# A change to a kernel

A Trainium2 kernel in raw Bass. Each change is traced through the code before it is run; then its result is given, and at the end why.

## The inputs

From the reference program:

~~~python
D_MODEL = 1024
BATCH = 1
SEQ = 512
DEPTH = 1
GDN_HEADS = 4
GDN_HEAD_DIM = 128
GDN_WIDTH = GDN_HEADS * GDN_HEAD_DIM
CONV_WIDTH = 4
CHUNK = 64
SWA_HEADS = 8
SWA_HEAD_DIM = 64
SWA_WIDTH = SWA_HEADS * SWA_HEAD_DIM
DILATED_CONFIGS = ((128, 1), (512, 4), (2048, 16))
BAND_BLOCK = 128
MIX_WIDTH = GDN_WIDTH + SWA_WIDTH
IN_SIZES = (3 * GDN_WIDTH, GDN_WIDTH, GDN_HEADS, GDN_HEADS, SWA_WIDTH, SWA_WIDTH, SWA_WIDTH)
IN_COLS = sum(IN_SIZES)
IN_SPLITS = tuple(int(c) for c in np.cumsum(IN_SIZES)[:-1])
D_FF = 2816
FFN_CONV_WIDTH = 3
RMS_EPS = 1e-6
L2_EPS = 1e-6
SSM_GROUP = 16
SSM_STATE = 64
SSM_WIDTH = D_MODEL // 2
SSM_GROUPS = SSM_WIDTH // SSM_GROUP
HEAD_DIM = 64
N_HEADS = D_MODEL // HEAD_DIM
N_KV = N_HEADS // 4
HPG = N_HEADS // N_KV
ATTN_WIDTH = N_HEADS * HEAD_DIM
KV_WIDTH = N_KV * HEAD_DIM
CMP_BLOCK = 32
CMP_STRIDE = 16
CMP_HIDDEN = 4 * HEAD_DIM
SLC_BLOCK = 64
SLC_TOPK = 16
WINDOW = 512
Q_CHUNK = 64
FORCED_SCORE = 1e4
N_GROUPS = 4
EPS = 1e-6
def setup_inputs(seed=0):
    out = dict(first_inputs(seed))
    for name, value in second_inputs(seed + 1).items():
        if name != "x":
            out[name + "_2"] = value
    return out
def setup_inputs(seed=0):
    import zlib
    import numpy as np
    out = dict(_drawn_inputs(seed))
    spreads = {}
    factors = {'ln1': 2.932,
     'gdn_norm': 5.278,
     'ln2': 3.687,
     'ada_b_2': 3.891,
     'norm1_g_2': 8.0,
     'ssm_lam_re_2': 8.0,
     'ssm_lam_im_2': 5.3,
     'ssm_log_dt_2': 5.835,
     'ssm_b_re_2': 7.019,
     'ssm_b_im_2': 7.405,
     'ssm_c_re_2': 8.0,
     'ssm_c_im_2': 7.351,
     'nsa_cmp_pos_2': 8.0,
     'norm2_g_2': 3.656,
     'moe_b_group_2': 8.0,
     'moe_b_expert_2': 8.0,
     'final_g_2': 2.786}
    for name, (base, spread) in spreads.items():
        noise = np.random.default_rng([zlib.crc32(name.encode()), seed]).standard_normal(out[name].shape)
        drawn = base * np.exp(spread * noise) if base else spread * noise
        out[name] = __import__('jax').numpy.asarray(drawn.astype(out[name].dtype))
    for name, factor in factors.items():
        out[name] = (out[name] * factor).astype(out[name].dtype)
    return out
~~~

## The kernel

This version passes the check below. Parts that the changes do not touch are left out, as marked.

~~~python
import math
from contextlib import ExitStack
import numpy as np
import concourse.bass as bass
from concourse import mybir
F32 = mybir.dt.float32
ALU = mybir.AluOpType
ACT = mybir.ActivationFunctionType
AX = mybir.AxisListType.X
NEG = -1e30
U32 = mybir.dt.uint32
F32R = mybir.dt.float32r
NSLOT = 4
NEXP = 32
NDYN = 7
NBLK = NEXP + NDYN
SKIP = 8192.0
SLOT = 4096
ARENA = 52900
BASE = 40612
def layout(items):
    at, n = {}, 0
    for name, *shape in items:
        w = int(np.prod(shape))
        at[name] = (n, shape)
        n += w
    return at, n
CONST_ITEMS = [("ident", 128), ("ones", 128), ("triU", 128), ("blk", 128), ("m1", 128), ("mb", 5, 128),
               ("ndist", 512), ("lnc", 512), ("cb", 512), ("cmpm", 4, 32), ("valid", 4), ("iota32", 32),
               ("iota16", 16), ("iota", 128), ("triS", 128), ("tokv", 2, 8), ("pid", 1)]
COLS_ITEMS = [("ln1", 8), ("ln2", 8), ("n1", 8), ("n2", 8), ("cqkv", 4, 12), ("gdn", 1), ("fconv", 3, 22),
# ... lines 32 to 34 left out
CONST_AT, CONST_N = layout(CONST_ITEMS)
COLS_AT, COLS_N = layout(COLS_ITEMS)
def shape_constants():
# ... lines 38 to 40 left out
    def level(b):
        row, col = i[None, :], i[:, None]
        return (row // (2 * b) == col // (2 * b)) & (row // b % 2 == 1) & (col // b % 2 == 0)
# ... lines 44 to 46 left out
    dist = 128 * off + i[:, None] - np.tile(i, 4)[None, :]
# ... lines 48 to 56 left out
    c["iota32"] = np.tile(np.arange(32), (128, 1))
    c["iota16"] = np.tile(np.arange(16), (128, 1))
    c["iota"] = np.tile(i, (128, 1))
# ... lines 60 to 65 left out
    def __init__(self, e, sem):
        self.e, self.sem, self.n, self.seen, self.load = e, sem, 0, {}, 0.0
    def wait(self, *toks):
        for t in toks:
            if t is None:
                continue
            if isinstance(t, list):
                self.wait(*t)
                continue
            sem, v = t
            if v > self.seen.get(sem.name, 0):
                self.e.wait_ge(sem, v)
                self.seen[sem.name] = v
    def mark(self, ins):
        ins.then_inc(self.sem, 1)
        self.n += 1
        return (self.sem, self.n)
    def last(self):
        return (self.sem, self.n) if self.n else None
    def __call__(self, fn, *toks):
        self.wait(*toks, self.last())
        return self.mark(fn(self.e))
def program(nc, I, out, dbg=None, stop=None):
    ctx = ExitStack()
    def sem(name):
        return ctx.enter_context(nc.semaphore(name))
    with ctx:
        M = ctx.enter_context(nc.sbuf_tensor("arena", [128, BASE], F32))
        PS = ctx.enter_context(nc.psum_tensor("banks", [128, 8, 512], F32))
        V = Engine(nc.vector, sem("s_v"))
        A = Engine(nc.scalar, sem("s_a"))
        G = Engine(nc.gpsimd, sem("s_g"))
        PE = Engine(nc.tensor, sem("s_pe"))
        SY = Engine(nc.sync, sem("s_sy"))
        compute = [V, A, G, PE]
        xs_d = nc.dram_tensor("xs_rows", (512, 1024), F32, kind="Internal").ap()
        xb_d = nc.dram_tensor("x_rows", (512, 1024), F32, kind="Internal").ap()
        y_d = nc.dram_tensor("y_rows", (1024, 1024), F32, kind="Internal").ap()
# ... lines 104 to 106 left out
        def open_upper(name, shape, dtype):
            own = ExitStack()
            t = own.enter_context(nc.sbuf_tensor(f"{name}{len(kept)}", shape, dtype))
            kept.append(name)
            upper.append(own)
            return t
        kept = []
        parts = {}
        def open_hx():
            parts["hx"] = open_upper("hx", [128, 2, 8, 512], F32R)
        def open_units():
            parts["u"] = open_upper("units", [128, 4, 2, 512], F32R)
            parts["free"] = [None] * 4
            parts["at"] = 0
        def open_plain(at):
            ext["at"] = at
            ext["tensor"] = open_upper("plain", [128, ARENA - at], F32)
        def close_upper(n=1):
            for _ in range(n):
                upper.pop().close()
        ctx.callback(lambda: close_upper(len(upper)))
        HX_END = BASE + 8192
        open_hx()
        open_units()
        def alloc(*shape):
            n = int(np.prod(shape))
            if top[0] < BASE < top[0] + n:
                top[0] = ext["at"]
            o = top[0]
            top[0] += n
            assert top[0] <= ARENA, top[0]
            return view(o, *shape)
        def view(o, *shape):
            n = int(np.prod(shape))
            if o < BASE:
                assert o + n <= BASE, (o, n)
                ap = M[:, o:o + n]
            else:
                ap = ext["tensor"][:, o - ext["at"]:o - ext["at"] + n]
            if len(shape) == 2:
                ap = ap.rearrange("p (a b) -> p a b", a=shape[0])
            elif len(shape) == 3:
                ap = ap.rearrange("p (a b c) -> p a b c", a=shape[0], b=shape[1])
            return ap
        def bc(ap, *shape):
            return ap.to_broadcast([128, *shape])
# ... lines 153 to 155 left out
        def take():
            for _ in range(8):
                b = bank_at[0]
                bank_at[0] = (b + 1) % 8
                if not bank_held[b]:
                    bank_held[b] = True
                    PE.wait(bank_free[b])
                    return b, PS[:, b, :]
            raise RuntimeError("banks")
        def give(b, *toks):
            bank_held[b] = False
            bank_free[b] = list(toks)
# ... lines 168 to 171 left out
        ring_free = [[] for _ in range(NSLOT)]
        ring_at = [0]
        def stream(src):
            s = next(x % NSLOT for x in range(ring_at[0], ring_at[0] + NSLOT) if ring_free[x % NSLOT] is not None)
            ring_at[0] = (s + 1) % NSLOT
            SY.wait(ring_free[s])
            ring_free[s] = None
            n = src.shape[-1]
            nc.sync.dma_start(ring[s][:, 0:n], src).then_inc(ring_sem[s], 16)
            ring_n[s] += 16
            return s, ring[s], (ring_sem[s], ring_n[s])
        def stream_rows(rows, offset, done, *toks):
            s = next(x % NSLOT for x in range(ring_at[0], ring_at[0] + NSLOT) if ring_free[x % NSLOT] is not None)
            ring_at[0] = (s + 1) % NSLOT
            G.wait(ring_free[s], *toks)
            ring_free[s] = None
            nc.gpsimd.indirect_dma_start(out=ring[s], out_offset=None, in_=rows, in_offset=offset,
                                            bounds_check=NEXP * 128 - 1, oob_is_err=False).then_inc(done, 16)
            return s, ring[s]
        def unload(s, tok):
            ring_free[s] = [tok]
        def reserve(slots, *engines):
            for s in slots:
                for e in engines:
                    e.wait(ring_free[s])
                ring_free[s] = None
            return slots[0] * SLOT
        def give_back(slots, *toks):
            for s in slots:
                ring_free[s] = list(toks)
        dma_n = [0]
        def fetch(dst, src, *toks):
            s = sem(f"s_d{dma_n[0]}")
            dma_n[0] += 1
            A.wait(*toks)
            nc.scalar.dma_start(dst, src).then_inc(s, 16)
            return (s, 16)
        stores = []
        def store(dst, src, *toks):
            s = sem(f"s_o{len(stores)}")
            SY.wait(*toks)
            nc.sync.dma_start(dst, src).then_inc(s, 16)
            stores.append((s, 16))
        def fence():
            toks = [e.last() for e in compute]
            for e in compute:
                e.wait(*toks)
        def dump(name, ap, *toks):
            if dbg is not None and name in dbg:
                if len(ap.shape) == 3:
                    ap = ap.rearrange("p a b -> p (a b)")
                store(dbg[name], ap, *toks, *[e.last() for e in compute])
                for e in compute:
                    e.wait(stores[-1])
        def pick(cost_v, cost_a):
            if V.load + cost_v <= A.load + cost_a:
                V.load += cost_v
                return V
            A.load += cost_a
            return A
# ... lines 232 to 244 left out
        def group(o, pairs):
            n = len(pairs)
            for k, (l, r) in enumerate(pairs):
                ins = nc.tensor.matmul(o, l, r, start=(k == 0), stop=(k == n - 1))
            return ins
        def tp(o, i, rows=128):
            return nc.tensor.transpose(o, i, ident[0:rows, 0:rows])
        cst = alloc(CONST_N)
        col = alloc(COLS_N)
        def part(base, at, name):
            o, shape = at[name]
            ap = base[:, o:o + int(np.prod(shape))]
            if len(shape) == 2:
                ap = ap.rearrange("p (a b) -> p a b", a=shape[0])
            if len(shape) == 3:
                ap = ap.rearrange("p (a b c) -> p a b c", a=shape[0], b=shape[1])
            return ap
        K = {n: part(cst, CONST_AT, n) for n, *_ in CONST_ITEMS}
        C = {n: part(col, COLS_AT, n) for n, *_ in COLS_ITEMS}
# ... lines 264 to 275 left out
        def rstd(r, ss, width, eps, *toks):
            n = r.shape[-1]
            m, q = rs_tmp[:, 0:n], rs_tmp[:, 16:16 + n]
            t = V(lambda e: e.tensor_scalar(m, ss, 1.0 / width, eps, ALU.mult, ALU.add), *toks)
            t = A(lambda e: e.activation(r, m, ACT.Sqrt), t)
            V(lambda e: e.reciprocal(r, r), t)
            V(lambda e: e.tensor_tensor(q, r, r, ALU.mult))
            V(lambda e: e.tensor_tensor(q, q, m, ALU.mult))
            V(lambda e: e.tensor_scalar(q, q, -0.5, 1.5, ALU.mult, ALU.add))
            return V(lambda e: e.tensor_tensor(r, r, q, ALU.mult))
        def row_rstd(x, junk, ss, r, tx):
            tx = tx if isinstance(tx, list) and len(tx) == 4 else [tx] * 4
            for t in (0, 2, 1, 3):
                if t % 2:
                    tv = V(lambda e: e.tensor_tensor_reduce(junk[1], x[:, t, :], x[:, t, :], 1.0, 0.0, ALU.mult,
                                                            ALU.add, ss[:, t:t + 1]), tx[t])
                else:
                    ta = A(lambda e: e.activation(junk[0], x[:, t, :], ACT.Square, accum_out=ss[:, t:t + 1]), tx[t])
            return rstd(r, ss, 1024.0, 1e-6, ta, tv)
        def to_fm(src, dst, nf, tok, scale=None, bias=None, at=0):
# ... lines 296 to 307 left out
        def to_hx(src, tok, scale, bias=None, tmps=None):
            H = parts["hx"]
# ... lines 310 to 336 left out
        def split(src, tok, eng):
            i = parts["at"]
            parts["at"] = (i + 1) % 4
            hi, lo = parts["u"][:, i, 0, :], parts["u"][:, i, 1, :]
            t = A(lambda e: e.activation(hi, src, ACT.Copy), tok, parts["free"][i])
            return hi, lo, eng(lambda e: e.tensor_tensor(lo, src, hi.bitcast(F32), ALU.subtract), t), i
        later = []
        def flush():
            while later:
                later.pop(0)()
        def gemm4(w, tw, act, nk, tokens, banks=None, first=True, last=True, weng=(V, V)):
            if banks is None:
                while sum(bank_held) > 4:
# ... lines 350 to 372 left out
        def of_hx(tok):
            H = parts["hx"]
            return lambda k: (H[:, 0, k, :], H[:, 1, k, :], tok, None)
        def of_tiles(src, tok, eng=None):
            return lambda k: split(src[:, k, :], tok, eng or G)
        def hx_group(o, q, small_w):
            H = parts["hx"]
            return group(o, [(H[:, m, k, q].bitcast(F32), small_w[:, k, :]) for k in range(8) for m in range(2)])
        x_v = lambda name: I[name].rearrange("(t p) d -> p t d", p=128)
        pbase = top[0]
# ... lines 383 to 405 left out
        th = to_hx(x, tr, C["ln1"])
        def gemm_fm(w, tw, rhs, nk, nsub, trhs, width=512):
            for s in range(nsub):
                b, p = take()
                PE.wait(tw, trhs)
                ins = group(p, [(w[:, k, s * 128:(s + 1) * 128], rhs[:, k, :]) for k in range(nk)])
                yield s, b, p, PE.mark(ins)
        def w8(r, n=512):
            return r[:, 0:8 * n].rearrange("p (k n) -> p k n", k=8)
        def padded(dst, s, p, tm):
            for half in range(2):
                rows = slice(64 * half, 64 * half + 64)
                t = evac(dst[rows, 2 * s + half, :], p[rows, :], tm, eng=V)
            return t
        def zero_halves(dst, n):
            for half in range(2):
                rows = slice(64 - 64 * half, 128 - 64 * half)
                t = G(lambda e: e.memset(dst[rows].rearrange("p (a b) n -> p a b n", b=2)[:, :, half, :], 0.0))
            return t
# ... lines 425 to 428 left out
        def conv_qkv(f, b, p, tm):
            pd, ac = pad[f % 2], acc[f % 2]
            t = A(lambda e: e.activation(pd[:, 3:515], p, ACT.Copy), tm, tpad.get(f - 2))
            give(b, t)
            for j in range(4):
                wj = C["cqkv"][:, j, f:f + 1]
                if j == 0:
                    t = V(lambda e: e.tensor_scalar(ac, pd[:, 0:512], wj, None, ALU.mult), t, tacc[f % 2])
                else:
                    t = V(lambda e: e.scalar_tensor_tensor(ac, pd[:, j:j + 512], wj, ac, ALU.mult, ALU.add))
            tpad[f] = t
            tacc[f % 2] = A(lambda e: e.activation(cT[:, f, :], ac, ACT.Silu), t)
# ... lines 441 to 447 left out
        sl, r, tw = stream(I["w_in"][3])
        banks, tm, ts = gemm4(w8(r), tw, act_h, 8, True)
# ... lines 450 to 461 left out
        sl, r, tw = stream(I["w_in"][6])
        banks, tm, ts = gemm4(w8(r), tw, act_h, 8, True)
# ... lines 464 to 477 left out
        def run(*parts):
            parts = [p if isinstance(p, tuple) else (p, 1.0) for p in parts]
            due = [0.0] * len(parts)
            live = [True] * len(parts)
            while any(live):
                for n, (g_, rate) in enumerate(parts):
                    due[n] += rate if any(l for m, l in enumerate(live) if m != n) else 1.0
                    while live[n] and due[n] >= 1.0:
                        due[n] -= 1.0
                        live[n] = next(g_, g_) is not g_
        def attention(heads, tables, scratch, finish):
            P = [view(scratch + 512 * i, 512) for i in range(4)]
            T = [view(scratch + 2048 + 512 * i, 512) for i in range(3)]
# ... lines 491 to 543 left out
        def swa_table(h):
            return tabs[h % 2], V(lambda e: e.scalar_tensor_tensor(
                tabs[h % 2], K["ndist"], float(2.0 ** -(h + 1)), K["lnc"], ALU.mult, ALU.add))
        def swa_finish(h, o, den, tok):
            t = V(lambda e: e.reciprocal(rden[:, h % 2, :], den), tok)
            return V(lambda e: e.tensor_tensor(yb[:, :, h * 64:(h + 1) * 64], o,
                                               bc(rden[:, h % 2, :].unsqueeze(2), 4, 64), ALU.mult), tok, t)
# ... lines 551 to 556 left out
        to_fm(yb, yT, 4, V.last(), at=4)
# ... lines 558 to 562 left out
        AT, XT, X = view(o_c, 4, 512), view(o_c + 2048, 4, 512), view(o_c + 4096, 4, 512)
# ... lines 564 to 568 left out
        Y, U, O = view(o_q, 4, 512), view(o_q + 2048, 4, 512), view(o_q + 4096, 4, 512)
        KT, BT, QT, DT = alloc(4, 512), alloc(4, 512), alloc(4, 512), alloc(4, 512)
        Vb, Ke, Kd = alloc(4, 512), alloc(4, 512), yT[:, 0:4, :]
        PT, WT = BT, QT
# ... lines 573 to 597 left out
        ins = nc.tensor.matmul(p[:, 16:32], K["blk"], g[:, 1, :], start=True, stop=True)
# ... lines 599 to 649 left out
        for t in range(4):
            R, E = hv(Y[:, t, :]), hv(U[:, t, :])
# ... lines 652 to 734 left out
        S, vn = X[:, 0, :], X[:, 1, :]
# ... lines 736 to 789 left out
            def add(n, t, b, p, tm):
                dst = resid[:, t, n * 512:(n + 1) * 512]
                if scale is not None:
                    V(lambda e: e.tensor_tensor(p, p, scale[:, n * 512:(n + 1) * 512], ALU.mult), tm)
                give(b, V(lambda e: e.tensor_tensor(dst, dst, p, ALU.add), tm))
# ... lines 795 to 812 left out
        def normed(x, xs, gain, bias, tmps, *toks):
            A.wait(*toks)
            V.wait(*toks)
            tr = row_rstd(x, [xs[:, 0, :], xs[:, 1, :]], ss, r4, V.last())
            done = []
            for t in range(4):
                eng = G if t % 2 else V
                done.append(eng(lambda e: e.tensor_scalar(xs[:, t, :], x[:, t, :], r4[:, t:t + 1], None, ALU.mult), tr))
            return to_hx(xs, done, gain, bias, tmps)
# ... lines 822 to 832 left out
        def modulation(c):
            sl, r, tw = stream(I["ada"][c])
            ac, w = ada_acc[c % 2], w8(r)
            V(lambda e: e.tensor_scalar(ac, w[:, 0, :], cs[:, 0:1], None, ALU.mult), tw, t_cs, t_ada.get(c - 2))
            for k in range(1, 8):
                t = V(lambda e: e.scalar_tensor_tensor(ac, w[:, k, :], cs[:, k:k + 1], ac, ALU.mult, ALU.add))
            unload(sl, t)
            return lambda: mod_sum(c, ac, t)
        def mod_sum(c, ac, t):
            b, p = take()
            PE.wait(t)
            for s in range(4):
                ins = nc.tensor.matmul(p[:, s:s + 1], ac[:, s * 128:(s + 1) * 128], ones[:, 0:1], start=True, stop=True)
            t_ada[c] = PE.mark(ins)
            give(b, V(lambda e: e.tensor_tensor(mod[:, 4 * c:4 * c + 4], p[:, 0:4], C["adab"][:, 4 * c:4 * c + 4],
                                                ALU.add), t_ada[c]))
# ... lines 849 to 929 left out
        def project(chunk, tokens, put):
            sl, r, tw = stream(I["w_in2"][chunk])
            banks, tm, ts = gemm4(w8(r), tw, act_h, 8, tokens)
            unload(sl, ts)
            later.extend([lambda s=s, b=banks[s], tm=tm: give(b[0], put(s, b[1], tm)) for s in range(4)])
# ... lines 935 to 938 left out
        def put_c(s, p, tm):
            dst = (kc2, vc2)[s // 2]
            t = None
            for half in range(2):
                gg_ = 2 * (s % 2) + half
                src = p[64 * half:64 * half + 64, :]
                t = A(lambda e: e.activation(dst[0:64, gg_, :], src, ACT.Copy), tm, t)
                t = V(lambda e: e.tensor_copy(dst[64:128, gg_, 0:511], src[:, 1:512]), t)
            return t
        project(2, False, put_c)
        zero_halves(kTs, 8)
        project(3, False, lambda s, p, tm: padded(kTs, s, p, tm))
        project(4, True, lambda s, p, tm: evac(vsw[:, s, :], p, tm))
        project(5, False, lambda s, p, tm: evac(uT[:, s, :], p, tm))
        b, p = take()
        for t in range(4):
# ... lines 955 to 969 left out
        for kv in range(2):
            sl, r, tw = stream(I["cmp_w1"][kv])
            w = r[:, :].rearrange("p (k n) -> p k n", k=16)
            src = (kc2, vc2)[kv]
            PE.wait(tw, V.last(), A.last())
            for hh in range(2):
                b, p = take()
# ... lines 977 to 987 left out
                give(b, ta, tb)
            unload(sl, PE.last())
            b, p = take()
            PE.wait(ta)
# ... lines 992 to 1013 left out
        qv = lambda h: qT[64 * (h // 4 % 2):64 * (h // 4 % 2) + 64, 4 * (h // 8) + h % 4, :]
        cp = [view(pbase + 2048 + 512 * i, 16, 32) for i in range(2)]
        cpt = [view(pbase + 3072 + 512 * i, 512) for i in range(2)]
        gv = gates.rearrange("p t (b h) -> p t b h", b=3)
        for t in range(4):
            S_ = cp[t % 2]
# ... lines 1020 to 1036 left out
            V(lambda e: e.tensor_reduce(mx, S_, AX, ALU.max))
            tv = V(lambda e: e.tensor_tensor(S_, S_, bc(mx.unsqueeze(2), 16, 32), ALU.subtract))
            ta = A(lambda e: e.activation(Sf, Sf, ACT.Exp, scale=0.125), tv)
            V(lambda e: e.reduce_sum(dn, S_, AX), ta)
# ... lines 1041 to 1047 left out
            give(b, te)
            bs = [take(), take()]
            PE.wait(te)
            for gi in range(4):
                ins = nc.tensor.matmul(bs[gi // 2][1][:, 256 * (gi % 2):256 * (gi % 2) + 256],
                                       cpt[t % 2][:, 128 * gi:128 * gi + 128], vcD[:, gi, :], start=True, stop=True)
            tm = PE.mark(ins)
            for n in range(2):
                tv = V(lambda e: e.tensor_tensor(
                    att[:, t, 512 * n:512 * n + 512].rearrange("p (h d) -> p h d", h=8),
                    bs[n][1].rearrange("p (h d) -> p h d", h=8), bc(dn[:, 8 * n:8 * n + 8].unsqueeze(2), 8, 64),
                    ALU.mult), tm)
                give(bs[n][0], tv)
        dump("att0", att)
        fence()
# ... lines 1063 to 1065 left out
        for br in range(2):
            for h in range(16):
                gi = h // 4
                heads2.append((qT[:, 4 * (h // 8) + h % 4, :], kTs[:, 4 * br + gi, :],
                               lambda s, br=br, gi=gi: vsw[:, s, 256 * br + 64 * gi:256 * br + 64 * gi + 64]))
        def fin2(n, o, den, tok):
            br, h = divmod(n, 16)
            V(lambda e: e.reciprocal(rd[:, h % 2, :], den), tok)
            V(lambda e: e.tensor_tensor(rd[:, h % 2, :], rd[:, h % 2, :], gv[:, :, 1 + br, h], ALU.mult))
            f = fin[h % 2]
            tv = V(lambda e: e.tensor_tensor(f, o, bc(rd[:, h % 2, :].unsqueeze(2), 4, 64), ALU.mult), tok, t_fin.get(n - 2))
            dst = att[:, :, 64 * h:64 * h + 64]
            t_fin[n] = G(lambda e: e.tensor_tensor(dst, dst, f, ALU.add), tv)
            return tv
        t_fin = {}
        def ssm():
# ... lines 1082 to 1084 left out
            EA, EB = view(o + 3072, 2, 16, 16), view(o + 3584, 2, 16, 32)
# ... lines 1086 to 1092 left out
            RND = 12582912.0
            INV2PI = 0.15915494309189535
            TWOPI = 6.283185
            def wrap(dst, tmp_, *toks):
                V(lambda e: e.tensor_scalar(tmp_, dst, RND, RND, ALU.add, ALU.subtract), *toks)
                return V(lambda e: e.tensor_tensor(dst, dst, tmp_, ALU.subtract))
            ta = A(lambda e: e.activation(dt_, C["ldt"], ACT.Exp))
            yield
# ... lines 1101 to 1129 left out
            V(lambda e: e.tensor_tensor(aim, mag, sw_, ALU.mult))
            V(lambda e: e.tensor_scalar(are, are, 1.0, None, ALU.subtract))
            lre, lim = C["lre"], C["lim"]
            V(lambda e: e.tensor_tensor(a1, lre, lre, ALU.mult))
# ... lines 1134 to 1143 left out
            V(lambda e: e.tensor_tensor(a2, are, lim, ALU.mult))
            V(lambda e: e.tensor_tensor(a1, a1, a2, ALU.subtract))
            V(lambda e: e.tensor_tensor(ci, a1, den, ALU.mult))
            b3 = lambda ap: ap.rearrange("p (a b) -> p a b", a=16)
            crb, cib = bc(cr.unsqueeze(2), 16, 32), bc(ci.unsqueeze(2), 16, 32)
            for m, (s0, s1, op) in enumerate(((0, 1, ALU.subtract), (1, 0, ALU.add))):
                yield
                V(lambda e: e.tensor_tensor(b3(bbd[:, m, :]), sm[:, s0], crb, ALU.mult), tsm)
# ... lines 1152 to 1165 left out
            def tables(s):
                if s < 16:
                    ca, sa = bc(EA[:, 0, s, :].unsqueeze(2), 16, 32), bc(EA[:, 1, s, :].unsqueeze(2), 16, 32)
                    cb, sb_ = bc(EB[:, 0, s, :].unsqueeze(1), 16, 32), bc(EB[:, 1, s, :].unsqueeze(1), 16, 32)
                    cl, sl_, g1 = tb[s % 2]
                    G(lambda e: e.tensor_tensor(a3d(cl), ca, cb, ALU.mult), t_v.get(s - 2), t_sin, t_bb)
                    G(lambda e: e.tensor_tensor(a3d(g1), sa, sb_, ALU.mult))
                    G(lambda e: e.tensor_tensor(cl, cl, g1, ALU.subtract))
                    yield
                    G(lambda e: e.tensor_tensor(a3d(sl_), sa, cb, ALU.mult))
                    G(lambda e: e.tensor_tensor(a3d(g1), ca, sb_, ALU.mult))
                    t_g[s] = G(lambda e: e.tensor_tensor(sl_, sl_, g1, ALU.add))
            def inputs(s):
                if s < 16:
                    oo = 32 * (s % 4)
                    pr[s] = []
                    for m in range(2):
                        b, p = take()
                        ins = nc.tensor.matmul(p, bbT[oo:oo + 32, m, 128 * (s // 4):128 * (s // 4) + 128],
                                               uT[oo:oo + 32, s // 4, :], start=True, stop=True)
                        pr[s].append((b, p, PE.mark(ins)))
            def outputs(s, tg, re, im):
                oo, f = 32 * (s % 4), s // 4
# ... lines 1189 to 1191 left out
                PE.wait(tg)
                nc.tensor.matmul(yp[oo:oo + 32, :], sm[:, 2, s, :], re, start=True, stop=False)
                ins = nc.tensor.matmul(yp[oo:oo + 32, :], sm[:, 3, s, :], im, start=False, stop=True)
                t_y[s] = PE.mark(ins)
                if oo == 96:
# ... lines 1197 to 1203 left out
            for s in range(16):
                i = s % 2
                vr, vi, c1, c2, cl, sl_ = buf[i]
                (b0, p0, m0), (b1, p1, m1) = pr[s]
                V(lambda e: e.tensor_tensor(vr, p0, cl, ALU.mult), t_g[s], m0, t_y.get(s - 2))
                yield
                V(lambda e: e.tensor_tensor(c1, p1, sl_, ALU.mult), m1)
# ... lines 1211 to 1220 left out
                yield from tables(s + 1)
                V(lambda e: e.tensor_tensor(vi, vi, c2, ALU.subtract))
                yield
                mg = bc(mag[:, s:s + 1], 512)
# ... lines 1225 to 1231 left out
                tv = V(lambda e: e.tensor_tensor(vi, c2, sl_, ALU.mult))
                tg1 = G(lambda e: e.tensor_tensor(vr, vr, vi, ALU.subtract), tv)
                yield
                V(lambda e: e.tensor_tensor(c1, c1, sl_, ALU.mult))
# ... lines 1236 to 1251 left out
        tat = to_fm(att, attT, 8, [V.last(), G.last()])
        ssT = view(pbase + 2048, 4, 512)
        ta = A(lambda e: e.activation(uT.rearrange("p a b -> p (a b)"), uT.rearrange("p a b -> p (a b)"),
                                      ACT.Gelu_apprx_tanh), V.last())
        def put_s(s, p, tm):
            t = A(lambda e: e.activation(ssT[:, s, :], p, ACT.Sigmoid), tm)
            return V(lambda e: e.tensor_tensor(ssT[:, s, :], ssT[:, s, :], uT[:, s, :], ALU.mult), t)
        sl, r, tw = stream(I["glu"])
        banks, tm, ts = gemm4(r[:, 0:2048].rearrange("p (k n) -> p k n", k=4), tw, of_tiles(uT, ta), 4, False)
        unload(sl, ts)
        later += [lambda s=s, b=banks[s], tm=tm: give(b[0], put_s(s, b[1], tm)) for s in range(4)]
        mT = att.rearrange("p a b -> p (a b)").rearrange("p (f n) -> p f n", f=8)
        sg = [view(xo + 512 * i, 512) for i in range(8)]
        tm1 = [view(pbase + 512 * i, 512) for i in range(4)]
        slS, rS, twS = stream(I["ssm_wo"])
        wS = rS[:, :].rearrange("p (k n) -> p k n", k=4)
        t_sg, t_m1, t_m = {}, {}, {}
        def put_gate(s, m, p, tm):
            t_sg[s, m] = A(lambda e: e.activation(sg[4 * m + s], p, ACT.Sigmoid), tm, t_m.get((s, m)))
            return t_sg[s, m]
        def put_att(s, p, tm):
            t_m[s, 0] = V(lambda e: e.tensor_tensor(tm1[s], p, sg[s], ALU.mult), tm, t_sg[s, 0], t_m1.get(s))
            return t_m[s, 0]
        def put_ssm(c, s, p, tm):
            f = 4 * c + s
            t_m[s, 1] = V(lambda e: e.tensor_tensor(mT[:, f, :], p, sg[4 + s], ALU.mult), tm, t_sg[s, 1])
            t_m1[s] = G(lambda e: e.tensor_tensor(mT[:, f, :], mT[:, f, :], tm1[s], ALU.add), t_m[s, 1])
            return t_m[s, 1]
        for c in range(2):
            project(6 + c, False, lambda s, p, tm: put_gate(s, 0, p, tm))
            project(8 + c, False, lambda s, p, tm: put_gate(s, 1, p, tm))
            sl, r, tw = stream(I["nsa_wo"][c])
            banks, tm, ts = gemm4(w8(r), tw, of_tiles(attT, tat), 8, False)
            unload(sl, ts)
            later += [lambda s=s, b=banks[s], tm=tm: give(b[0], put_att(s, b[1], tm)) for s in range(4)]
            banks, tm, ts = gemm4(wS[:, :, 512 * c:512 * c + 512], twS, of_tiles(ssT, V.last()), 4, False)
            later += [lambda c=c, s=s, b=banks[s], tm=tm: give(b[0], put_ssm(c, s, b[1], tm)) for s in range(4)]
        unload(slS, ts)
        flush()
        x = view(xo, 4, 1024)
# ... lines 1292 to 1294 left out
        V.wait(tx)
        rtmp = [view(pbase + 128 * i, 128) for i in range(2)]
        gain_row, shift_row = view(o_att + 4096, 1024), view(o_att + 5120, 1024)
        later += [lambda: V.wait(row_of(mod[:, 16:24], grow, rtmp)),
# ... lines 1299 to 1302 left out
        fence()
        xs = view(pbase, 4, 1024)
        tr = row_rstd(x, [xs[:, 0, :], xs[:, 1, :]], ss, r4, V.last())
        th = []
        for t in range(4):
            tv = V(lambda e: e.scalar_tensor_tensor(xs[:, t, :], x[:, t, :], r4[:, t:t + 1], gain_row, ALU.mult,
                                                    ALU.mult), tr)
            th.append((V, G)[t % 2](lambda e: e.tensor_tensor(xs[:, t, :], xs[:, t, :], shift_row, ALU.add), tv))
        SY.wait(th)
        xs_sem = sem("s_xs")
# ... lines 1313 to 1336 left out
        R = lambda i: rt[:, i, :]
        def first_max(vals, n, mx, onehot, tmp_):
            io = bc(K["iota16"][:, 0:n].unsqueeze(1), 4, n)
            V(lambda e: e.tensor_reduce(mx, vals, AX, ALU.max))
            V(lambda e: e.tensor_tensor(onehot, vals, bc(mx.unsqueeze(2), 4, n), ALU.is_equal))
            V(lambda e: e.tensor_scalar(tmp_, onehot, -64.0, 64.0, ALU.mult, ALU.add))
            V(lambda e: e.tensor_tensor(tmp_, tmp_, io, ALU.add))
            V(lambda e: e.tensor_reduce(R(15), tmp_, AX, ALU.min))
            V(lambda e: e.tensor_tensor(onehot, io, bc(R(15).unsqueeze(2), 4, n), ALU.is_equal))
        first_max(lg[:, :, 0:4], 4, R(0), go, ge)
        V(lambda e: e.tensor_tensor(ge, lg[:, :, 0:4], bc(R(0).unsqueeze(2), 4, 4), ALU.subtract))
        t = A(lambda e: e.activation(ge, ge, ACT.Exp), V.last())
        V(lambda e: e.reduce_sum(R(1), ge, AX), t)
# ... lines 1350 to 1357 left out
        first_max(el, 8, R(3), oh[1], mk)
        V(lambda e: e.tensor_tensor(R(4), R(3), R(2), ALU.subtract))
        t = A(lambda e: e.activation(R(4), R(4), ACT.Exp), V.last())
        V(lambda e: e.tensor_scalar(R(5), R(4), 1.0, None, ALU.add), t)
# ... lines 1362 to 1390 left out
        V(lambda e: e.tensor_tensor_scan(cum, ones[:, 0:32], nov, 0.0, ALU.mult, ALU.add))
        V(lambda e: e.tensor_tensor(ob, cum, nov, ALU.subtract))
        io32 = K["iota32"]
        V(lambda e: e.tensor_tensor(blk, q_, bc(ob.unsqueeze(1), 4, 32), ALU.add))
        V(lambda e: e.tensor_scalar(blk, blk, 31.0, None, ALU.add))
        V(lambda e: e.tensor_scalar(q_, q_, 0.0, None, ALU.is_equal))
        V(lambda e: e.tensor_tensor(mks, bc(io32.unsqueeze(1), 4, 32), blk, ALU.subtract))
        V(lambda e: e.tensor_tensor(mks, mks, q_, ALU.mult))
        V(lambda e: e.tensor_tensor(blk, blk, mks, ALU.add))
# ... lines 1400 to 1402 left out
                V(lambda e: e.tensor_reduce(dst[:, k, :], mks, AX, ALU.add))
        ohi = [alloc(128) for _ in range(8)]
        ohb = [alloc(2, NBLK) for _ in range(8)]
        for n in range(8):
            t, k = n // 2, n % 2
            V(lambda e: e.tensor_scalar(ohi[n], K["iota"], ik[:, k, t:t + 1], None, ALU.is_equal))
            for m in range(2):
                tv = V(lambda e: e.tensor_scalar(ohb[n][:, m, :], K["iota"][:, 0:NBLK], bk[:, k, t:t + 1],
                                                 K["tokv"][:, m, n:n + 1], ALU.is_equal, ALU.mult))
        b, p = take()
        PE.wait(tv)
        tm = PE.mark(group(p[:, 0:2 * NBLK], [(ohi[n], fl2(ohb[n])) for n in range(8)]))
        tb_, td_ = alloc(2, NBLK), alloc(2, NBLK)
        idx = alloc(2, NBLK).bitcast(U32)
        V(lambda e: e.tensor_copy(fl2(tb_), p[:, 0:2 * NBLK]), tm)
        give(b, V.last())
        V(lambda e: e.tensor_scalar(td_, tb_, 0.0, SKIP, ALU.is_equal, ALU.mult))
        V(lambda e: e.scalar_tensor_tensor(td_, tb_, -1.0, td_, ALU.add, ALU.add))
        tidx = V(lambda e: e.tensor_copy(idx, td_))
        dd = alloc(2, NDYN, 32)
        ej, full = alloc(NDYN), alloc(NDYN)
        idw = alloc(NDYN).bitcast(U32)
        jj = bc(K["iota16"][:, 0:NDYN].unsqueeze(2), NDYN, 32)
        V(lambda e: e.tensor_tensor(dd[:, 0], bc(ob.unsqueeze(1), NDYN, 32), jj, ALU.is_le))
        V(lambda e: e.tensor_tensor(dd[:, 1], bc(cum.unsqueeze(1), NDYN, 32), jj, ALU.is_gt))
        V(lambda e: e.tensor_tensor(dd[:, 0], dd[:, 0], dd[:, 1], ALU.mult))
        V(lambda e: e.tensor_reduce(full, dd[:, 0], AX, ALU.add))
        V(lambda e: e.tensor_scalar(full, full, -64.0, 64.0, ALU.mult, ALU.add))
        V(lambda e: e.tensor_tensor(dd[:, 0], dd[:, 0], bc(io32.unsqueeze(1), NDYN, 32), ALU.mult))
        V(lambda e: e.tensor_reduce(ej, dd[:, 0], AX, ALU.add))
        V(lambda e: e.tensor_tensor(ej, ej, full, ALU.add))
        V(lambda e: e.tensor_scalar(ej, ej, 128.0, K["pid"][:, 0:1], ALU.mult, ALU.add))
        tidw = V(lambda e: e.tensor_copy(idw, ej))
        gx = [view(o_att, 1024), view(o_att + 1024, 1024), alloc(1024)]
        sgb = [view(pbase + 3072 + 256 * i, 256) for i in range(2)]
        yo = [view(pbase + 1024 * i, 1024) for i in range(3)]
        V.wait(txs)
        A.wait(txs)
        o3 = reserve([3], SY)
        dnr = [view(o3, 2048), view(o3 + 2048, 2048), alloc(2048)]
        MP = open_upper("moe_parts", [128, 11264], F32R)
        wp = [[MP[:, 2048 * i + 1024 * m:2048 * i + 1024 * m + 1024].rearrange("p (k n) -> p k n", k=2)
               for m in range(2)] for i in range(3)]
        xp = [[MP[:, 6144 + 2048 * i + 1024 * m:6144 + 2048 * i + 1024 * m + 1024] for m in range(2)] for i in range(2)]
        aT = [alloc(256) for _ in range(2)]
        dn_sem, gx_sem, yo_sem = [[sem(f"s_{n}{i}") for i in range(3)] for n in ("dn", "gx", "yo")]
        for i in range(3):
            tz = G(lambda e: e.memset(gx[i], 0.0), [e.last() for e in compute])
        G.wait(txs, tidx, tz)
        dn_first = [e.last() for e in compute]
        gu_rows = I["moe_gu"].rearrange("e p n -> (e p) n")
        dn_rows = I["moe_dn"].rearrange("e p n -> (e p) n")
        off = lambda ap: bass.IndirectOffsetOnAxis(ap=ap, axis=0)
        t_tp, t_dn, t_x, t_a, t_act, loads, t_up, t_read, t_ap = {}, {}, {}, {}, {}, {}, {}, {}, {}
        def gather(i):
            if i < NBLK:
                G.wait(t_tp.get(i - 3))
                nc.gpsimd.indirect_dma_start(
                    out=gx[i % 3], out_offset=None, in_=xs_d, in_offset=off(idx[:, 1, i:i + 1]),
                    bounds_check=511, oob_is_err=False).then_inc(gx_sem[i % 3], 16)
        def load_up(i):
            if i in loads or i >= NBLK:
                return
            if i < NEXP:
                loads[i] = stream(I["moe_gu"][i])
            else:
                s_ = sem(f"s_dyn{i - NEXP}")
                loads[i] = (*stream_rows(gu_rows, off(idw[:, i - NEXP:i - NEXP + 1]), s_, tidw), (s_, 16))
        def load_down(i):
            if i in loads_dn or i >= NBLK:
                return
            if i < NEXP:
                SY.wait(t_dn.get(i - 3), dn_first)
                nc.sync.dma_start(dnr[i % 3], I["moe_dn"][i]).then_inc(dn_sem[i % 3], 16)
                loads_dn[i] = (dn_sem[i % 3], 16 * (i // 3 + 1))
            else:
                s_ = sem(f"s_dyd{i - NEXP}")
                G.wait(t_dn[i - 3], dn_first)
                nc.gpsimd.indirect_dma_start(
                    out=dnr[i % 3], out_offset=None, in_=dn_rows, in_offset=off(idw[:, i - NEXP:i - NEXP + 1]),
                    bounds_check=NEXP * 128 - 1, oob_is_err=False).then_inc(s_, 16)
                loads_dn[i] = (s_, 16)
        loads_dn = {}
        wq, wfree = [], [None] * 3
        for i in range(NBLK + 2):
            wq += [("up", i - 1, n) for n in range(4) if 1 <= i <= NBLK]
        at, ready = [0], {}
        def split_next():
            if at[0] == len(wq):
                return
            n = at[0]
            at[0] += 1
            kind, j, m = wq[n]
            sl, r, tw = loads[j]
            src = (r if kind == "up" else dnr[j % 3])[:, 1024 * m:1024 * m + 1024]
            hi, lo = [q.rearrange("p k n -> p (k n)") for q in wp[n % 3]]
            t = A(lambda e: e.activation(hi, src, ACT.Copy), tw if kind == "up" else loads_dn[j], wfree[n % 3])
            t = V(lambda e: e.tensor_tensor(lo, src, hi.bitcast(F32), ALU.subtract), t)
            ready[kind, j, m] = (n % 3, t)
            t_read.setdefault((kind, j), []).append(t)
            if (kind, m) == ("up", 3):
                ring_free[sl] = t_read[kind, j]
        def mm3(o, st, mv, first, last):
            nc.tensor.matmul(o, st[0], mv[0], start=first, stop=False)
            nc.tensor.matmul(o, st[0], mv[1], start=False, stop=False)
            return nc.tensor.matmul(o, st[1], mv[0], start=False, stop=last)
        for i in range(NBLK + 2):
            if i < NBLK:
                for m in ((0, 1, 2) if i == 0 else (i + 2,)):
                    gather(m)
                tgx = (gx_sem[i % 3], 16 * (i // 3 + 1))
                load_up(i)
                load_down(i)
                if i + 1 >= NEXP:
                    load_up(i + 1)
                PE.wait(tgx)
                bs = [take(), take()]
                for f in range(8):
                    ins = tp(bs[f // 4][1][:, (f % 4) * 128:(f % 4 + 1) * 128], gx[i % 3][:, f * 128:(f + 1) * 128])
                    if f % 4 == 3:
                        PE.mark(ins)
                t_tp[i] = PE.last()
                t_x[i] = []
                for n in range(2):
                    h, l = [q[:, 512 * n:512 * n + 512] for q in xp[i % 2]]
                    t = A(lambda e: e.activation(h, bs[n][1], ACT.Copy), t_tp[i], t_up.get(i - 2))
                    t_x[i].append(V(lambda e: e.tensor_tensor(l, bs[n][1], h.bitcast(F32), ALU.subtract), t))
                    give(bs[n][0], t_x[i][-1])
            j = i - 2
            if j >= 0:
                b, p = take()
                PE.wait(t_a[j])
                for f in range(2):
                    ins = tp(p[:, f * 128:(f + 1) * 128], sgb[j % 2][:, f * 128:(f + 1) * 128])
                t_act[j] = PE.mark(ins)
                t_ap[j] = A(lambda e: e.activation(aT[j % 2], p[:, 0:256], ACT.Copy), t_act[j], t_dn.get(j - 2))
                give(b, t_ap[j])
            up = 0 <= i - 1 < NBLK
            while i == 1 and at[0] < 3:
                split_next()
            if up:
                j = i - 1
                bu, pu = take()
                PE.wait(t_x[j])
                for k in range(8):
                    u, tw = ready["up", j, k // 2]
                    PE.wait(tw)
                    st = [q[:, 128 * k:128 * k + 128] for q in xp[j % 2]]
                    ins = mm3(pu, st, [q[:, k % 2, :] for q in wp[u]], k == 0, k == 7)
                    if k % 2:
                        wfree[u] = PE.mark(ins)
                        split_next()
                t_up[j] = PE.last()
            if up:
                j = i - 1
                ta = A(lambda e: e.activation(sgb[j % 2], pu[:, 0:256], ACT.Silu), t_up[j], t_act.get(j - 2))
                t_a[j] = V(lambda e: e.tensor_tensor(sgb[j % 2], sgb[j % 2], pu[:, 256:512], ALU.mult), ta)
                give(bu, t_a[j])
            j = i - 2
            if j >= 0:
                bs = [take(), take()]
                PE.wait(t_ap[j])
                wd = dnr[j % 3].rearrange("p (k n) -> p k n", k=2)
                PE.wait(loads_dn[j])
                for n in range(2):
                    ins = group(bs[n][1], [(aT[j % 2][:, 128 * k:128 * k + 128], wd[:, k, n * 512:(n + 1) * 512])
                                           for k in range(2)])
                    PE.mark(ins)
                t_dn[j] = PE.last()
                te = []
                for n in range(2):
                    te.append(evac(yo[j % 3][:, n * 512:(n + 1) * 512], bs[n][1], t_dn[j],
                                   (yo_sem[j % 3], 16 * (j // 3)) if j >= 3 else None, eng=A))
                    give(bs[n][0], te[-1])
                if i + 1 >= NEXP:
                    load_down(i + 1)
                G.wait(te)
                nc.gpsimd.indirect_dma_start(
                    out=y_d, out_offset=off(idx[:, 0, j:j + 1]), in_=yo[j % 3], in_offset=None,
                    bounds_check=1023, oob_is_err=False).then_inc(yo_sem[j % 3], 16)
        give_back([3], *[e.last() for e in compute])
        tall = [(yo_sem[i], 16 * len(range(i, NBLK, 3))) for i in range(3)]
        yr = y_d.rearrange("(t p k) d -> t p (k d)", p=128, k=2)
        for t in range(4):
            yt = ring[t][:, 0:2048]
            ty = fetch(yt, yr[t], tall, ring_free[t], V.last())
            V(lambda e: e.tensor_scalar(yt[:, 0:1024], yt[:, 0:1024], R(5)[:, t:t + 1], None, ALU.mult), ty)
            V(lambda e: e.scalar_tensor_tensor(yt[:, 0:1024], yt[:, 1024:2048], R(6)[:, t:t + 1], yt[:, 0:1024],
                                               ALU.mult, ALU.add))
            V(lambda e: e.tensor_tensor(yt[:, 0:1024], yt[:, 0:1024], grow, ALU.mult))
            V(lambda e: e.tensor_tensor(x[:, t, :], x[:, t, :], yt[:, 0:1024], ALU.add))
        tl = fetch(grow, I["fg"], V.last())
        A.wait(V.last(), txs)
        tr = row_rstd(x, [xs[:, 0, :], xs[:, 1, :]], ss, r4, V.last())
        for t in range(4):
            tv = V(lambda e: e.scalar_tensor_tensor(x[:, t, :], x[:, t, :], r4[:, t:t + 1], grow, ALU.mult, ALU.mult), tr, tl)
            store(out[:].rearrange("(t p) d -> t p d", p=128)[t], x[:, t, :], tv)
        SY.wait(*stores)
def lay_out(w):
    f = lambda n: np.asarray(w[n], np.float32)
    def chunks(m, kt=None):
        k, n = m.shape
        return np.ascontiguousarray(m.reshape(k // 128, 128, n // 512, 512).transpose(2, 1, 0, 3)
                                    .reshape(n // 512, 128, -1))
    def tiles(v):
        v = v.reshape(*v.shape[:-1], -1, 128)
        return np.moveaxis(v, -1, 0).reshape(128, -1)
    def rep(v):
        return np.broadcast_to(v.reshape(1, -1), (128, v.size))
# ... lines 1612 to 1634 left out
    def state(v):
        v = v.reshape(16, 128, *v.shape[2:])
        return np.moveaxis(v, 1, 0)
    def diag(v):
        v = v.reshape(16, 2, 64, 16)
        o = np.zeros((16, 2, 64, 2, 16), np.float32)
        for g in range(2):
            o[:, g, :, g, :] = v[:, g]
        return np.moveaxis(o.reshape(16, 128, 32), 1, 0)
# ... lines 1644 to 1669 left out
def kernel(**inputs):
    import concourse.bacc as _bacc
    from concourse.bass_utils import run_bass_kernel_spmd as _run
    nc = _bacc.Bacc("TRN2", target_bir_lowering=False, num_devices=1)
    arrays, I = {}, {}
    for name, a in lay_out(inputs).items():
        a = np.ascontiguousarray(a, dtype=np.float32)
        arrays[f"in_{name}"] = a
        I[name] = nc.dram_tensor(f"in_{name}", a.shape, F32, kind="ExternalInput").ap()
    out = nc.dram_tensor("out_0", (512, 1024), F32, kind="ExternalOutput").ap()
# ... lines 1680 to 1683 left out
~~~

## The check

Each version is built for the chip and then run in the instruction-level simulator with its race detector on. The run must end, and the outputs must be finite and agree with the reference within bounds. A version can fail by a data race, a semaphore race, a deadlock, NaN or inf, wrong values, a read of memory that it has not written, or a refusal by the build. The simulator fills memory that was never written with NaN and refuses most reads of bytes that still belong to an earlier tile.

## Change 1, to the kernel above

~~~diff
--- before.py
+++ after.py
@@ -1445,6 +1445,7 @@
                for m in range(2)] for i in range(3)]
         xp = [[MP[:, 6144 + 2048 * i + 1024 * m:6144 + 2048 * i + 1024 * m + 1024] for m in range(2)] for i in range(2)]
         aT = [alloc(256) for _ in range(2)]
+        xf = [view(pbase + 3584 + 256 * i, 256) for i in range(2)]
         dn_sem, gx_sem, yo_sem = [[sem(f"s_{n}{i}") for i in range(3)] for n in ("dn", "gx", "yo")]
         for i in range(3):
             tz = G(lambda e: e.memset(gx[i], 0.0), [e.last() for e in compute])
@@ -1485,7 +1486,7 @@
         loads_dn = {}
         wq, wfree = [], [None] * 3
         for i in range(NBLK + 2):
-            wq += [("up", i - 1, n) for n in range(4) if 1 <= i <= NBLK]
+            wq += [("up", i - 1, n) for n in range(3) if 1 <= i <= NBLK]
         at, ready = [0], {}
         def split_next():
             if at[0] == len(wq):
@@ -1500,8 +1501,6 @@
             t = V(lambda e: e.tensor_tensor(lo, src, hi.bitcast(F32), ALU.subtract), t)
             ready[kind, j, m] = (n % 3, t)
             t_read.setdefault((kind, j), []).append(t)
-            if (kind, m) == ("up", 3):
-                ring_free[sl] = t_read[kind, j]
         def mm3(o, st, mv, first, last):
             nc.tensor.matmul(o, st[0], mv[0], start=first, stop=False)
             nc.tensor.matmul(o, st[0], mv[1], start=False, stop=False)
@@ -1524,10 +1523,14 @@
                 t_tp[i] = PE.last()
                 t_x[i] = []
                 for n in range(2):
-                    h, l = [q[:, 512 * n:512 * n + 512] for q in xp[i % 2]]
-                    t = A(lambda e: e.activation(h, bs[n][1], ACT.Copy), t_tp[i], t_up.get(i - 2))
-                    t_x[i].append(V(lambda e: e.tensor_tensor(l, bs[n][1], h.bitcast(F32), ALU.subtract), t))
-                    give(bs[n][0], t_x[i][-1])
+                    m = 512 - 256 * n
+                    h, l = [q[:, 512 * n:512 * n + m] for q in xp[i % 2]]
+                    src = bs[n][1][:, 0:m]
+                    t = A(lambda e: e.activation(h, src, ACT.Copy), t_tp[i], t_up.get(i - 2))
+                    t_x[i].append(V(lambda e: e.tensor_tensor(l, src, h.bitcast(F32), ALU.subtract), t))
+                    if n:
+                        t_x[i].append(A(lambda e: e.activation(xf[i % 2], bs[n][1][:, 256:512], ACT.Copy)))
+                    give(bs[n][0], t_x[i][n:])
             j = i - 2
             if j >= 0:
                 b, p = take()
@@ -1544,14 +1547,21 @@
                 j = i - 1
                 bu, pu = take()
                 PE.wait(t_x[j])
-                for k in range(8):
-                    u, tw = ready["up", j, k // 2]
-                    PE.wait(tw)
+                sl, r, tw = loads[j]
+                for k in range(6):
+                    u, t = ready["up", j, k // 2]
+                    PE.wait(t)
                     st = [q[:, 128 * k:128 * k + 128] for q in xp[j % 2]]
-                    ins = mm3(pu, st, [q[:, k % 2, :] for q in wp[u]], k == 0, k == 7)
+                    ins = mm3(pu, st, [q[:, k % 2, :] for q in wp[u]], k == 0, False)
                     if k % 2:
                         wfree[u] = PE.mark(ins)
                         split_next()
+                PE.wait(tw)
+                for k in (6, 7):
+                    ins = nc.tensor.matmul(pu, xf[j % 2][:, 128 * (k - 6):128 * (k - 5)], w8(r)[:, k, :], start=False,
+                                           stop=(k == 7))
+                PE.mark(ins)
+                unload(sl, PE.last())
                 t_up[j] = PE.last()
             if up:
                 j = i - 1
~~~

### Trace

1. The hunks, in order.
 - New `xf`: two 256-column F32 views at `pbase + 3584` and `pbase + 3840`.
 - `wq` holds three units per expert (m = 0..2) instead of four.
 - The ring release inside `split_next` is removed.
 - The evacuation of transposed x: n=0 still splits 512 columns. n=1 splits 256 columns into `xp` and copies bank columns 256:512 into `xf[i % 2]` on A. `give` receives a list slice.
 - The up product: k = 0..5 use the three-pass split. k = 6, 7 use one F32 matmul each from `xf` and the ring slot `r`. After them come a mark and `unload(sl, PE.last())`.

2. Space and owners of `xf`. `yo` covers pbase+0..3071, `sgb` covers 3072..3583, and `xf` covers 3584..4095. That is the tail of `xs = view(pbase, 4, 1024)`, so no growth occurs. The old bytes are row t=3 of `xs`, which the store to `xs_d` reads. `A.wait(txs)` stands before the expert loop, and A is the only writer of `xf`. Other readers of `xs` in 1313-1336 are left out. However, t_tp[0] follows a gather issued after `tz`, and `tz` waited on the last token of every compute engine. Closed by that `tz` line together with `G.wait(txs, tidx, tz)`.

3. Values. Bank `bs[1]` holds f = 4..7. Columns 0:256 are f = 4, 5 and go to `xp` columns 512:768, which k = 4, 5 read as 128k. Columns 256:512 are f = 6, 7 and go to `xf` columns 0:256, which are read as `128 * (k - 6)`. Weights: unit m covers `1024 * m`, which is k = 2m and 2m+1 at 512 each. `w8(r)[:, k, :]` is columns 512k of the same slot, so k = 6, 7 are columns 3072:4096. All eight k are added once. `start` is true only at k=0 and `stop` only at k=7, in one bank with nothing else opened there. Both operands of the new matmuls are F32 in SBUF with 512 output columns, one full PSUM bank.

4. Split queue, first trip. At i=1 the `while` issues (0,0), (0,1), (0,2) into wp 0, 1, 2. In the product for j=0, k=1 frees wp[0] and splits (1,0). k=3 gives (1,1) and k=5 gives (1,2). `loads[1]` exists, because `load_up(1)` ran at the top of i=1. A middle trip, i=20: j=19 consumes units 57..59 and splits expert 20, whose load was issued in that trip. Last trip, i=39: at[0] = 117 = 39·3 = len(wq), so `split_next` returns. Each index `n % 3` equals m, and the PE mark at odd k becomes the `wfree` token for that buffer. No unit is missing.

5. Ring slots. Slot 3 is reserved, so three remain. Could the later release starve `next(...)`? At i=20 only expert 19 is held when 20 is loaded, since 18 was unloaded at i=19. At i=31, experts 30 and 31 are held and 32 is added: three. At i=32, 30 has been unloaded, so 31, 32, 33 are held: three. It fits.

6. Does the single PE token cover the readers of the slot? A reads `src` in the split, V waits on A, PE waits on `ready`'s V token, and PE then reads k = 6, 7 and marks. `unload(sl, PE.last())` therefore follows A, V and PE. PE's `wait(tw)` is on the ring semaphore's recorded value. The next DMA on that slot waits for the PE mark, so no later increment can meet it. For dynamic experts the semaphore is private. The closure in `split_next` has its own `sl, r, tw`, so the loop's names survive.

7. Deadlock. SY's or G's load into a reused slot waits on a PE product of an earlier trip. That product needs loads issued still earlier. Load 33 at i=32 waits on the product of j=30, done at i=31, whose weights were loaded by i=30. The chain goes backward only.

8. Reuse of `xf[i % 2]`. The third A instruction has no token of its own. A has already waited on `t_up.get(i - 2)` at its split copies, and `t_up[j]` is taken after the new mark. PE waits on all three entries of `t_x[j]`. The data hazards close both ways.

9. `give(bs[n][0], t_x[i][n:])`: at n=0 the list has one entry, and at n=1 the slice is [V, A]. `wait` recurses into lists, so the next `take` of that bank waits for both engines.

10. Neighbours of the added A instruction at n=1. The order is: A copies `src` (bank columns 0:256) to h. V waits on that token and reads `src` in the same bank for the subtract. A then reads `bs[n][1][:, 256:512]`, waiting only on `self.last()`, its own copy. Is anything between V's read and A's second read? Both are released by the same A token. V's token is appended to `t_x[i]` but A never waits for it there. In the earlier version A's next PSUM access after the h copy was in another bank.

11. Example i=0 with banks b and b+1: V reads b+1 columns 0:256 over 128 partitions while A reads b+1 columns 256:512 over the same 128 partitions. Different columns do not separate them. The Trainium skill's PSUM page says ScalarE-read against VectorE-read on one bank and quadrant raises PSUM_COLLISION even at disjoint columns, with wrong data read. The kernel's own `put_c` chains its A and V reads of one bank through `t` in both directions although their destinations are disjoint, which serves only this rule. In the up stage `t_a` waits for `ta` before V reads `pu`. Here the matching wait is absent, and it is absent in all 39 trips.

12. Forecast. Addresses, values, ring slots, tokens for reuse and progress all close. What remains is the unordered pair A (`xf` copy) and V (`l` subtract) in one PSUM bank, met first at i=0. Both accesses are reads, so a detector that looks only at bytes would let them pass. One that tracks bank conflicts should report them. The expected failure is a PSUM bank conflict.

Verdict before the run: it fails with a data race (chance of passing: 21 in 100).

### Result

The version failed with a data race.

~~~text
PsumBankConflict: PSUM bank conflict (core 0): DVE READ(banks) and the earlier Activation READ(banks) both use PSUM bank 0, partitions 0-31, and nothing orders them: the earlier instruction is Activation instruction #997 and engine DVE is only synchronized with Activation instructions through #996.
Prior Instruction I-16313 : ACT Activation wait:S[s_a]>=989 out=[dt.float32@arena_set+24728:[[40612, 128], [1, 256]]] in=[dt.float32@banks_set+256:[[4096, 128], [1, 256]], 0, 1, 0] func=ActivationFunctionType.Copy  update:S[s_a]++1
Current Instruction I-16311 : DVE TensorTensor wait:S[s_v]>=1890 out=[dt.float32r@moe_parts7_set+7680:[[11264, 128], [1, 256]]] in=[dt.float32@banks_set:[[4096, 128], [1, 256]], dt.float32@moe_parts7_set+6656:[[11264, 128], [1, 256]]] op=AluOpType.subtract  update:S[s_v]++1
~~~

## Trying a fix

Steps 10 and 11 found it. DVE I-16311 reads banks at 0 while Activation I-16313 reads them at 256; DVE is ordered only after #996, not #997. The `xf` copy must wait for V's subtract token, `t_x[i][-1]`.

~~~diff
--- before.py
+++ after.py
@@ -1530,5 +1530,5 @@
                     t_x[i].append(V(lambda e: e.tensor_tensor(l, src, h.bitcast(F32), ALU.subtract), t))
                     if n:
-                        t_x[i].append(A(lambda e: e.activation(xf[i % 2], bs[n][1][:, 256:512], ACT.Copy)))
+                        t_x[i].append(A(lambda e: e.activation(xf[i % 2], bs[n][1][:, 256:512], ACT.Copy), t_x[i][-1]))
                     give(bs[n][0], t_x[i][n:])
             j = i - 2
~~~

The argument is evaluated before the append, so it is V's token for n=1. Both reads of the bank then follow one another, and `give` still passes both tokens. The new wait points only to an earlier instruction, so it closes no cycle. The remaining risk is a second fault hidden behind this one: numeric bounds with mixed F32 and F32R products in one accumulation, or an owner of the `xf` bytes in a left-out line. Chance of passing: 88 in 100.

The patched version passed the check.

The run confirms that V's token on the `xf` copy removes the reported conflict and that the rest of the change passes; the patched version was not run on a chip. It cures the fault, since the two reads of the bank are now in order. It gives up the overlap of the subtract with the copy, which the rule forbids anyway. Making V's subtract wait for the copy would serve as well.

## Why change 1 failed

The deciding rule is the PSUM page's: two engines are kept apart by bank and quadrant, not by address, and reads against reads count. The result on a chip can be wrong: that page reports PSUM_COLLISION and wrong read data for overlapping ScalarE and VectorE reads. Whether these two overlap there is not run. Before the change, A made one copy of that bank and V waited for it.

The trace in hindsight. The forecast was right, and by the true cause. Step 11 decided it, on the facts of step 10. One side remark in step 11 is false: the `put_c` chain "serves only this rule". Its V-to-A edge joins V reading rows 0-63 to A reading rows 64-127, which are different quadrants; that chain also makes the one returned `t` cover both engines for `give`. Step 12 left open whether the checker counts two reads; the message settles that it does. The patched version's pass supports steps 3 to 7 on values, slots and progress in the simulator. Step 3's F32 type for the ring slot rests on a declaration that is left out.

To carry over. When a change adds an access to a PSUM bank by one engine, check that it is ordered against every other engine's access to that bank and quadrant, even when the columns are disjoint and both only read.
